# A change to a kernel

A Trainium2 kernel in Tile. Each change is traced through the code before it is run; then its result is given, and at the end why.

## The inputs

From the reference program:

~~~python
D_MODEL = 1024
BATCH = 1
SEQ = 128
DEPTH = 2
DEC_BATCH = 1
DEC_SEQ = 512
PAST_LEN = 128
GRID_W = 64
N_MOD = 9
D_FF = 2816
EPS = 1e-6
POOL_GROUPS = 4
POOL_GW = 64
POOL_W = POOL_GROUPS * POOL_GW
POOL_WINDOWS = (2, 4, 8, 16)
SGU_GROUPS = 4
SGU_GW = 64
SGU_W = SGU_GROUPS * SGU_GW
CHUNK = 128
MLA_HEADS = 8
QK_NOPE = 64
QK_ROPE = 32
V_HEAD = 64
Q_LORA = 256
KV_LORA = 128
MLA_W = MLA_HEADS * V_HEAD
ROPE_THETA = 10000.0
Q_BLOCK = 128
CONV_W = 256
CONV_K = 3
N_BRANCH = 4
IN_WIDTHS = (POOL_W, SGU_W, SGU_W, Q_LORA, KV_LORA, QK_ROPE, CONV_W, CONV_W, CONV_W)
IN_SPLITS = tuple(int(v) for v in np.cumsum(IN_WIDTHS)[:-1])
D_IN = int(sum(IN_WIDTHS))
kernel_name = 'hybrid_diffusion_parallel_mixer_step'
_drawn_inputs = setup_inputs
def setup_inputs(seed: int = 0) -> dict:
    key = jax.random.key(seed)
    ks = iter(jax.random.split(key, 40))
    def nrm(shape, scale):
        return jax.random.normal(next(ks), shape, jnp.float32) * scale
    def gain(shape):
        return 1.0 + nrm(shape, 0.02)
    D, L = D_MODEL, DEPTH
    return {
        'x_prompt': nrm((BATCH, SEQ, D), 1.0),
        'x_sample': nrm((DEC_BATCH, DEC_SEQ, D), 1.0),
        'cache_ckv': nrm((DEC_BATCH, DEPTH, PAST_LEN, KV_LORA), 1.0),
        'cache_krope': nrm((DEC_BATCH, DEPTH, PAST_LEN, QK_ROPE), 1.0),
        'c': nrm((DEC_BATCH, D), 1.0),
        'c_ctx': nrm((D,), 1.0),
        'w_mod': nrm((L, D, N_MOD * D), 0.5 * D ** -0.5),
        'b_mod': nrm((L, N_MOD * D), 0.01),
        'g_pre': gain((L, 3, D)),
        'g_post': gain((L, 3, D)),
        'w_ffn_gu': nrm((L, 2, D, 2 * D_FF), D ** -0.5),
        'w_ffn_dn': nrm((L, 2, D_FF, D), D_FF ** -0.5),
        'w_in': nrm((L, D, D_IN), D ** -0.5),
        'w_pool': nrm((L, POOL_GROUPS, POOL_GW, POOL_GW), POOL_GW ** -0.5),
        'pool_scale': gain((L, POOL_W)),
        'g_sgu': gain((L, SGU_W)),
        'w_sgu': nrm((L, SGU_GROUPS, CHUNK, CHUNK), CHUNK ** -0.5),
        'b_sgu': 1.0 + nrm((L, SGU_GROUPS, CHUNK), 0.01),
        'g_q': gain((L, Q_LORA)),
        'w_uq': nrm((L, Q_LORA, MLA_HEADS * (QK_NOPE + QK_ROPE)), Q_LORA ** -0.5),
        'g_kv': gain((L, KV_LORA)),
        'w_ukv': nrm((L, KV_LORA, MLA_HEADS * (QK_NOPE + V_HEAD)), KV_LORA ** -0.5),
        'conv_w': nrm((L, CONV_K, CONV_W), CONV_K ** -0.5),
        'w_br_pool': nrm((L, POOL_W, D), POOL_W ** -0.5),
        'w_br_sgu': nrm((L, SGU_W, D), SGU_W ** -0.5),
        'w_br_mla': nrm((L, MLA_W, D), MLA_W ** -0.5),
        'w_br_conv': nrm((L, CONV_W, D), CONV_W ** -0.5),
        'w_gate': nrm((L, D, N_BRANCH * D), D ** -0.5),
        'b_gate': nrm((L, N_BRANCH * D), 0.01),
        'w_o': nrm((L, D, D), D ** -0.5),
    }
def setup_inputs(seed=0):
    import zlib
    import numpy as np
    out = dict(_drawn_inputs(seed))
    spreads = {}
    factors = {'cache_ckv': 8.0,
     'cache_krope': 8.0,
     'b_mod': 2.977,
     'g_post': 5.329,
     'pool_scale': 8.0,
     'g_sgu': 8.0,
     'b_sgu': 8.0,
     'g_q': 8.0,
     'g_kv': 2.87,
     'b_gate': 8.0}
    for name, (base, spread) in spreads.items():
        noise = np.random.default_rng([zlib.crc32(name.encode()), seed]).standard_normal(out[name].shape)
        drawn = base * np.exp(spread * noise) if base else spread * noise
        out[name] = __import__('jax').numpy.asarray(drawn.astype(out[name].dtype))
    for name, factor in factors.items():
        out[name] = (out[name] * factor).astype(out[name].dtype)
    return out
~~~

## The kernel

This version passes the check below. Parts that the changes do not touch are left out, as marked.

~~~python
from contextlib import ExitStack
import numpy as np
import concourse.bass as bass
import concourse.tile as tile
from concourse import mybir
from concourse.masks import make_identity
F32 = mybir.dt.float32
F32R = mybir.dt.float32r
BF16 = mybir.dt.bfloat16
I32 = mybir.dt.int32
AF = mybir.ActivationFunctionType
ALU = mybir.AluOpType
AX = mybir.AxisListType
P = 128
DEPTH = 2
D = 1024
KC = 8
TP = 128
TS = 512
T = TP + TS
HW = T // 2
NJ = 22
PARTS = (8, 7, 7)
HEADS = 8
NK = TP + 128 + TS
EPS = 1e-6
SM_SCALE = 96.0 ** -0.5
PADW = 672
PO, SO = 8, 152
PTW = 5 * 256 + P
WN = 4 * NK + 2 * 1152 + 2 * PTW + T
Z_KV, Z_KR, Z_CQ, Z_ZP, Z_T, Z_C, Z_SQ = 0, T, 2 * T, 4 * T, 4 * T + 2 * PADW, 4 * T + 5 * PADW, 4 * T + 7 * PADW
LN2 = 0.6931471805599453
C_BMOD, C_GPRE, C_GPOST, C_BGATE = 0, 72, 96, 120
C_PSC, C_GSGU, C_GQ, C_GKV, C_CONV = 152, 154, 156, 158, 159
C_N = 165
IN_UNITS = ("ckv", "kr", "cq0", "cq1", "zp0", "zp1", "zc0", "zx0", "zb0",
            "zc1", "zx1", "zb1", "u0", "u1")
class Task:
    def __init__(self, name, fn, units=(), side=0, gen=(), lo="v"):
        self.name, self.fn, self.units, self.side, self.gen, self.lo = name, fn, units, side, gen, lo
class Kernel:
    def __init__(self, tc, ctx, a):
        self.tc, self.nc, self.ctx, self.a = tc, tc.nc, ctx, a
        self.n = 0
    def nm(self, s):
        self.n += 1
        return f"{s}_{self.n}"
    def setup(self):
        tc, nc, ctx, a = self.tc, self.nc, self.ctx, self.a
        pool = lambda name, bufs, **kw: ctx.enter_context(tc.tile_pool(name=name, bufs=bufs, **kw))
        self.const = pool("const", 1)
        self.slots = pool("slots", 1)
        self.wp = pool("wp", 3)
        self.tp = pool("tp", 4)
        self.psum = pool("psum", 4, space=bass.MemoryType.PSUM)
        self.dram = pool("dram", 1, space=bass.MemoryType.DRAM)
        c = self.const
        self.ones = c.tile([P, P], F32, name="ones")
        nc.vector.memset(self.ones, 1.0)
        self.ident = c.tile([P, P], F32, name="ident")
        make_identity(nc, self.ident)
        self.rsb = c.tile([P, 1], F32, name="rsb")
        nc.vector.memset(self.rsb, 0.5 * LN2 * (127.0 - 0.0430))
        self.par, self.mod, self.co = [], [], []
        for l in range(DEPTH):
            pt = c.tile([P, C_N], F32, name=f"par{l}")
            nc.scalar.dma_start(pt, a["params"][l])
            self.par.append(pt)
            self.mod.append(c.tile([P, 72, 2], F32, name=f"mod{l}"))
            self.co.append(c.tile([P, 6, KC, 2], F32, name=f"co{l}"))
        self.bg = c.tile([P, DEPTH, 32], F32, name="bg")
        for l in range(DEPTH):
            nc.vector.tensor_scalar_mul(self.bg[:, l, :], self.par[l][:, C_BGATE:C_BGATE + 32], 0.5)
        self.d_sc = self.dram.tile([P, 2, D], F32, name="d_sc")
        self.d_x = self.dram.tile([P, KC, T], F32, name="d_x")
        self.d_acc = self.dram.tile([KC, P, T], F32, name="d_acc")
    def ps(self):
        return self.psum.tile([P, 2, 512], F32, tag="ps", name=self.nm("ps"))
    def t3(self):
        return self.tp.tile([P, HW], F32, tag="t3", name=self.nm("t3"), bufs=5)
    def t6(self):
        return self.tp.tile([P, T], F32, tag="t6", name=self.nm("t6"), bufs=4)
    def s6(self):
        return self.tp.tile([P, T], F32, tag="s6", name=self.nm("s6"), bufs=3)
    def slot(self, s, dt):
        return self.slots.tile([P, KC, T], dt, tag=s, name=self.nm("slot" + s))
    def start_stream(self, tasks):
        self.plan = [(u, t.lo) for t in tasks for u in t.units]
        self.i_dma = self.i_split = self.i_get = 0
        self.raw, self.spl = {}, {}
    def unit_tile(self, w, dt, tag):
        if w > 256:
            return self.wp.tile([P, 1024], dt, tag=tag, name=self.nm(tag))[:, :w]
        return self.sp.tile([P, 256], dt, tag="s" + tag, name=self.nm("s" + tag), bufs=2 if tag == "raw" else 3)[:, :w]
    def advance(self, upto):
        nc = self.nc
        n = len(self.plan)
        while self.i_split < min(n, upto):
            while self.i_dma < min(n, self.i_split + 3):
                ap, _ = self.plan[self.i_dma]
                w = ap.shape[-1]
                if w <= 256 and self.sp is None:
                    break
                r = self.unit_tile(w, F32, "raw")
                nc.sync.dma_start(r, ap)
                self.raw[self.i_dma] = r
                self.i_dma += 1
            if self.i_split not in self.raw:
                return
            r = self.raw.pop(self.i_split)
            w = r.shape[-1]
            h = self.unit_tile(w, F32R, "wh")
            lo = self.unit_tile(w, F32R, "wl")
            self.split(h, lo, r, nc.gpsimd if self.plan[self.i_split][1] == "g" else nc.vector)
            self.spl[self.i_split] = (h, lo)
            self.i_split += 1
    def split(self, h, lo, src, eng=None):
        self.nc.scalar.copy(h, src)
        (eng or self.nc.vector).tensor_sub(lo, src, h.bitcast(F32))
    def run(self, tasks):
        self.start_stream(tasks)
        self.gens = {}
        self.sp = None
        for t in tasks:
            n = len(t.units)
            self.advance(self.i_get + n)
            ws = [self.spl.pop(self.i_get + k) for k in range(n)]
            self.i_get += n
            t.fn(*ws)
            if n:
                self.advance(self.i_get + 2)
            for _ in range(t.side):
                if self.side is not None:
                    next(self.side, None)
            for name, k in t.gen:
                for _ in range(k):
                    next(self.gens[name], None)
    def mm3(self, out, sts, mvs):
        nc = self.nc
        n = len(sts)
        for k in range(n):
            (sh, sl), (mh, ml) = sts[k], mvs[k]
            nc.tensor.matmul(out, sh, mh, start=(k == 0), stop=False)
            nc.tensor.matmul(out, sh, ml, start=False, stop=False)
            nc.tensor.matmul(out, sl, mh, start=False, stop=(k == n - 1))
    def proj(self, ps, w, nk, mv, halves=(0, 1), k0=0, first=True, last=True):
        wh, wl = w
        mh, ml = mv
        nc = self.nc
        for k in range(nk):
            ws = slice(k * P, (k + 1) * P)
            for i, (st, m) in enumerate(((wh, mh), (wh, ml), (wl, mh))):
                for hf in halves:
                    nc.tensor.matmul(ps[:, hf, :HW], st[:, ws], m[:, k0 + k, hf * HW:(hf + 1) * HW],
                                     start=(first and k == 0 and i == 0),
                                     stop=(last and k == nk - 1 and i == 2))
    def rsqrt(self, y, v, tmp):
        nc = self.nc
        nc.scalar.activation(y, v.bitcast(I32), AF.Exp, bias=self.rsb[:], scale=-0.5 * LN2 * 2.0 ** -23)
        for c in (1.5 + 1.67e-4, 1.5):
            nc.vector.scalar_tensor_tensor(tmp, y, -0.5, v, op0=ALU.mult, op1=ALU.mult)
            nc.vector.tensor_mul(tmp, tmp, y)
            nc.vector.scalar_tensor_tensor(y, tmp, c, y, op0=ALU.add, op1=ALU.mult)
    def rms_r(self, y, ssq, scale):
        nc = self.nc
        n = ssq.shape[-1]
        ps = self.ps()
        for i in range(n // HW):
            nc.tensor.matmul(ps[:, i, :HW], self.ones, ssq[:, i * HW:(i + 1) * HW], start=True, stop=True)
        v, tmp = (self.t3(), self.t3()) if n == HW else (self.t6(), self.t6())
        if n == HW:
            nc.vector.tensor_scalar(v, ps[:, 0, :HW], scale, EPS, op0=ALU.mult, op1=ALU.add)
        else:
            nc.vector.tensor_scalar(v.rearrange("p (a b) -> p a b", a=2), ps[:, :, :HW], scale, EPS,
                                    op0=ALU.mult, op1=ALU.add)
        self.rsqrt(y, v, tmp)
    def cond_silu(self):
        nc, a = self.nc, self.a
        sc = self.fp.tile([P, 2, D], F32, tag="sc", name=self.nm("sc"))
        self.sc = sc
        if self.sc_ready:
            nc.gpsimd.dma_start(sc, self.d_sc)
            return
        nc.scalar.dma_start(sc, a["cond"].partition_broadcast(P))
        th = self.fp.tile([P, 2 * D], F32, tag="th", name="th", bufs=1)
        th = th.rearrange("p (a b) -> p a b", a=2)
        nc.scalar.activation(th, sc, AF.Tanh, scale=0.5)
        nc.vector.tensor_scalar(th, th, 1.0, 0.5, op0=ALU.add, op1=ALU.mult)
        nc.vector.tensor_mul(sc, sc, th)
        nc.gpsimd.dma_start(self.d_sc, sc)
        self.sc_ready = True
    def mods(self, todo):
        nc, a = self.nc, self.a
        loads = {}
        def load(i):
            l, s, c = todo[i]
            wm = self.fp.tile([P, D], F32, tag="wm", name=self.nm("wm"), bufs=2)
            nc.gpsimd.dma_start(wm, a["w_mod"][l, s * KC + c])
            loads[i] = wm
        for i in range(len(todo)):
            if i == 0:
                load(0)
            if i + 1 < len(todo):
                load(i + 1)
            l, s, c = todo[i]
            wm = loads.pop(i)
            ch = s * KC + c
            for j in range(2):
                junk = self.fp.tile([P, D], BF16, tag="junk", name=self.nm("junk"), bufs=1)
                nc.vector.tensor_tensor_reduce(
                    junk, wm, self.sc[:, j, :], 1.0, self.par[l][:, C_BMOD + ch:C_BMOD + ch + 1],
                    ALU.mult, ALU.add, self.mod[l][:, ch, j:j + 1])
# ... lines 214 to 216 left out
    def section_done(self, l, s):
        nc = self.nc
        which, st = s % 3, s // 3
        m = self.mod[l][:, s * KC:(s + 1) * KC, :]
        if which == 1:
            g = self.par[l][:, C_GPRE + st * KC:C_GPRE + (st + 1) * KC]
            for j in range(2):
                nc.vector.scalar_tensor_tensor(self.co[l][:, st, :, j], m[:, :, j], 1.0, g,
                                               op0=ALU.add, op1=ALU.mult)
        elif which == 2:
            g = self.par[l][:, C_GPOST + st * KC:C_GPOST + (st + 1) * KC]
            for j in range(2):
                nc.vector.scalar_tensor_tensor(self.co[l][:, 3 + st, :, j], m[:, :, j],
                                               0.5 if st == 1 else 0.25, g,
                                               op0=ALU.mult, op1=ALU.mult)
    def segs(self, hf):
        return ((0, TP, 0), (TP, HW, 1)) if hf == 0 else ((HW, T, 1),)
    def chain(self, hf, post=None, pre=None, out=None):
        nc = self.nc
        s = slice(hf * HW, (hf + 1) * HW)
        if post is not None:
            l, st = post
            ge = self.co[l][:, 3 + st]
            r1 = self.R[:, s]
            self.rms_r(r1, self.ssq[:, s], 0.25 / D)
            yield
        if pre is not None:
            acc = self.acc[:, s]
        for c in range(KC):
            if post is not None:
                t = self.t3()
                nc.vector.tensor_mul(t, self.f[:, c, s], r1)
                for (b, e, cd) in self.segs(hf):
                    nc.vector.scalar_tensor_tensor(self.x[:, c, b:e], t[:, b - hf * HW:e - hf * HW],
                                                   ge[:, c, cd:cd + 1], self.x[:, c, b:e],
                                                   op0=ALU.mult, op1=ALU.add)
            if out is not None:
                nc.sync.dma_start(out[:, c, s], self.x[:, c, s])
            if pre is not None:
                if c == 0:
                    nc.scalar.activation(acc, self.x[:, c, s], AF.Square)
                else:
                    q = self.t3()
                    nc.scalar.activation(q, self.x[:, c, s], AF.Square)
                    nc.gpsimd.tensor_add(acc, acc, q)
            yield
        if pre is None:
            return
        l, st = pre
        r2 = self.R[:, s]
        self.rms_r(r2, acc, 1.0 / D)
        yield
        for c in range(KC):
            t = self.t3()
            h = self.t3()
            nc.vector.tensor_mul(t, self.x[:, c, s], r2)
            for (b, e, cd) in self.segs(hf):
                nc.scalar.activation(h[:, b - hf * HW:e - hf * HW], t[:, b - hf * HW:e - hf * HW],
                                     AF.Identity, bias=self.mod[l][:, 3 * st * KC + c, cd:cd + 1],
                                     scale=self.co[l][:, st, c, cd:cd + 1])
            self.split(self.hn[0][:, c, s], self.hn[1][:, c, s], h)
            yield
    def evac_branch(self, ps, c, hf, prev):
        nc = self.nc
        s = slice(hf * HW, (hf + 1) * HW)
        if prev:
            nc.vector.tensor_add(self.f[:, c, s], self.f[:, c, s], ps[:, hf, :HW])
        else:
            nc.scalar.copy(self.f[:, c, s], ps[:, hf, :HW])
        if c == 0:
            nc.scalar.activation(self.ssq[:, s], self.f[:, c, s], AF.Square)
        else:
            q = self.t3()
            nc.scalar.activation(q, self.f[:, c, s], AF.Square)
            nc.gpsimd.tensor_add(self.ssq[:, s], self.ssq[:, s], q)
    def boundary(self, prev, cur, post, pre):
        tasks = []
        def begin():
            prev["tail_begin"]()
            self.ssq, self.acc, self.R = self.s6(), self.s6(), self.s6()
            if pre is not None:
                if prev["hn"] is not None:
                    self.hn = prev["hn"]()
                else:
                    self.hn = (self.slot(self.hs[0], F32R), self.slot(self.hs[1], F32R))
            for hf in (0, 1):
                self.gens[hf] = self.chain(hf, post, pre, self.a["y"] if pre is None else None)
        def switch():
            prev["end"]()
            if pre is not None:
                self.h = self.hn
                cur["switch"]()
        def finish():
            for _ in self.gens[0]:
                pass
            if cur is not None:
                cur["begin"]()
        fst, snd = 1, 0
        tasks.append(Task("b_begin", begin))
        for c in range(KC):
            tasks.append(prev["tail"](c, fst))
        for c in range(KC):
            t = prev["tail"](c, snd)
            t.lo = "g" if c % 2 else "v"
            t.gen = ((fst, (1, 1, 1, 2, 2, 2, 1, 99)[c]),)
            tasks.append(t)
        tasks.append(Task("b_switch", switch))
        if cur is None:
            tasks.append(Task("b_fin", finish))
            return tasks
        for i, mk in enumerate(cur["head"]):
            t = mk(fst)
            t.lo = "g" if i % 2 else "v"
            t.gen = ((snd, (1, 3, 3, 2, 1, 99)[min(i, 5)]),)
            tasks.append(t)
        tasks.append(Task("b_fin", finish))
        for mk in cur["head"]:
            tasks.append(mk(snd))
        return tasks
    def ffn(self, l, st, mod_todo):
        a, nc = self.a, self.nc
        wg = a["w_gu"][2 * l + st // 2]
        wd = a["w_dn"][2 * l + st // 2]
        S = {}
        def begin():
            self.ph = ExitStack()
            self.fp = self.ph.enter_context(self.tc.tile_pool(name=self.nm("ffn"), bufs=1))
            self.side = None
            if mod_todo:
                self.cond_silu()
                self.side = self.mods(mod_todo)
            S["act"] = None
        def end():
            if self.side is not None:
                for _ in self.side:
                    pass
            self.side = None
            self.ph.close()
        def gate(j, jj, halves, side=0):
            def fn(w):
                if jj == 0 and S.get("part") != j:
                    S["part"] = j
                    S["act"] = [self.fp.tile([P, PARTS[0], T], F32R, tag=f"act{i}", name=self.nm("act"))
                                for i in range(2)]
                ps = self.ps()
                self.proj(ps, w, KC, self.h, halves)
                t = S["t", jj] = self.t6()
                for v, p in self.views(t, ps, halves):
                    nc.scalar.activation(v, p, AF.Tanh, scale=0.5)
                    nc.vector.scalar_tensor_tensor(v, v, 1.0, p, op0=ALU.add, op1=ALU.mult)
            return Task("gate", fn, (wg[j, 0],), side)
        def up(j, jj, halves, side=0):
            def fn(w):
                ps = self.ps()
                self.proj(ps, w, KC, self.h, halves)
                t = S["t", jj]
                for v, p in self.views(t, ps, halves):
                    nc.vector.tensor_mul(v, v, p)
                s = slice(halves[0] * HW, (halves[-1] + 1) * HW)
                self.split(S["act"][0][:, jj, s], S["act"][1][:, jj, s], t[:, s])
            return Task("up", fn, (wg[j, 1],), side)
        nhead = 3
        head = []
        for j in range(nhead):
            head.append(lambda hf, j=j: gate(j, j, (hf,)))
            head.append(lambda hf, j=j: up(j, j, (hf,)))
        mid = []
        j0 = 0
        for part, nj in enumerate(PARTS):
            for jj in range(nj):
                if j0 + jj >= nhead:
                    mid.append(gate(j0 + jj, jj, (0, 1), 1))
                    mid.append(up(j0 + jj, jj, (0, 1), 1))
            if part == len(PARTS) - 1:
                break
            for c in range(KC):
                def dn(w, c=c, part=part, nj=nj):
                    if c == 0 and part == 0:
                        self.f = self.slot(self.fs, F32)
                    ps = self.ps()
                    self.proj(ps, w, nj, S["act"])
                    fv = self.f[:, c, :].rearrange("p (a b) -> p a b", a=2)
                    if part == 0:
                        nc.scalar.copy(fv, ps[:, :, :HW])
                    else:
                        nc.vector.tensor_add(fv, fv, ps[:, :, :HW])
                mid.append(Task("down", dn, (wd[c][:, j0 * P:(j0 + nj) * P],), 1))
            j0 += nj
        def tail(c, hf):
            def fn(w):
                ps = self.ps()
                self.proj(ps, w, PARTS[-1], S["act"], (hf,))
                self.evac_branch(ps, c, hf, True)
            return Task("down2", fn, (wd[c][:, j0 * P:NJ * P],))
        return head, mid, tail, begin, end
    def views(self, t, ps, halves):
        if len(halves) == 2:
            return [(t.rearrange("p (a b) -> p a b", a=2), ps[:, :, :HW])]
        hf = halves[0]
        return [(t[:, hf * HW:(hf + 1) * HW], ps[:, hf, :HW])]
    def mixer(self, l):
        a, nc = self.a, self.nc
        par = self.par[l]
        iu = {n: a["w_in"][l, i] for i, n in enumerate(IN_UNITS)}
        M = {}
        dve, act, pool = nc.vector, nc.scalar, nc.gpsimd
        two = lambda t: t.rearrange("p (a b) -> p a b", a=2)
        def switch():
            self.ph = ExitStack()
            M["p"] = self.ph.enter_context(self.tc.tile_pool(name=self.nm("mix"), bufs=1))
            self.sp = M["p"]
            M["Z"] = M["p"].tile([P, WN], F32, tag="W", name=self.nm("Z"))
        def begin():
            pool.dma_start(self.d_x, self.x)
            sa = M["A"] = self.slots.tile([P, KC * T], F32, tag=self.xs, name=self.nm("sa"))
            M["cs"] = sa[:, KC * T - T:]
            pool.dma_start(M["cs"], a["rope"])
            M["att"] = sa[:, 2 * T + P:6 * T + P].rearrange("p (a t) -> p a t", a=4)
            sb = self.slots.tile([P, KC * T], F32R, tag=self.fs, name=self.nm("sb"))
            M["sb"] = sb
            M["cqn"] = [sb[:, i * 2 * T:(i + 1) * 2 * T].rearrange("p (a t) -> p a t", a=2) for i in range(2)]
            o = 4 * T
            M["ckvT"] = [sb[:, o + i * NK:o + (i + 1) * NK] for i in range(2)]
            for b in (0, 3):
                M["br", b] = [M["p"].tile([P, 2, T], F32R, tag=f"br{b}{i}", name=self.nm("br")) for i in range(2)]
            M["ck"], M["kr"] = sa[:, 0:NK], sa[:, NK:2 * NK]
            pool.dma_start(M["ck"][:, TP:TP + 128], a["c_ckv"][l])
            pool.dma_start(M["kr"][64:96, TP:TP + 128], a["c_kr"][l])
        def in_raw(name, o, hf):
            def fn(w):
                ps = self.ps()
                self.proj(ps, w, KC, self.h, (hf,))
                s = slice(hf * HW, (hf + 1) * HW)
                Z = M["Z"]
                act.copy(Z[:, o + s.start:o + s.stop], ps[:, hf, :HW])
                sq = {"ckv": 0, "cq0": T, "cq1": T}.get(name)
                if sq is not None:
                    d = Z[:, Z_SQ + sq + s.start:Z_SQ + sq + s.stop]
                    if name == "cq1":
                        q = self.t3()
                        act.activation(q, ps[:, hf, :HW], AF.Square)
                        pool.tensor_add(d, d, q)
                    else:
                        act.activation(d, ps[:, hf, :HW], AF.Square)
            return Task("in_" + name, fn, (iu[name],))
        def padded(buf, hf):
            if hf == 0:
                return ((slice(PO, PO + TP), slice(0, TP)), (slice(SO, SO + HW - TP), slice(TP, HW)))
            return ((slice(SO + HW - TP, SO + TS), slice(0, HW)),)
        def pads(x):
            pool.memset(x[:, 0:PO], 0.0)
            pool.memset(x[:, PO + TP:SO], 0.0)
            pool.memset(x[:, SO + TS:PADW], 0.0)
        def zp_buf(cc):
            return M["Z"][:, Z_ZP + cc * PADW:Z_ZP + (cc + 1) * PADW]
        def in_zp(cc, hf):
            def fn(w):
                ps = self.ps()
                self.proj(ps, w, KC, self.h, (hf,))
                x = zp_buf(cc)
                if hf == 1:
                    pads(x)
                for d, sl in padded(x, hf):
                    act.copy(x[:, d], ps[:, hf, sl])
            return Task("in_zp", fn, (iu[f"zp{cc}"],))
        head = [lambda hf: in_raw("ckv", Z_KV, hf), lambda hf: in_raw("kr", Z_KR, hf),
                lambda hf: in_raw("cq0", Z_CQ, hf), lambda hf: in_raw("cq1", Z_CQ + T, hf),
                lambda hf: in_zp(0, hf), lambda hf: in_zp(1, hf)]
        def norm_kv():
            Z = M["Z"]
# ... lines 487 to 489 left out
            for d, b, e in ((0, 0, TP), (TP + 128, TP, T)):
                dve.scalar_tensor_tensor(ck[:, d:d + e - b], Z[:, Z_KV + b:Z_KV + e], par[:, C_GKV:C_GKV + 1],
                                         r[:, b:e], op0=ALU.mult, op1=ALU.mult)
            self.split(M["ckvT"][0], M["ckvT"][1], ck)
            pool.dma_start(a["s_ckv"][l], ck[:, 0:TP])
            kr = M["kr"]
            rope(kr, Z[:, Z_KR:Z_KR + T], ((0, 0, TP), (TP + 128, TP, T)))
            pool.dma_start(a["s_kr"][l], kr[64:96, 0:TP])
        def norm_q():
            Z = M["Z"]
            r = self.t6()
            self.rms_r(r, Z[:, Z_SQ + T:Z_SQ + 2 * T], 1.0 / 256)
            for i in range(2):
                n = self.t6()
                dve.scalar_tensor_tensor(n, Z[:, Z_CQ + i * T:Z_CQ + (i + 1) * T], par[:, C_GQ + i:C_GQ + i + 1],
                                         r, op0=ALU.mult, op1=ALU.mult)
                self.split(M["cqn"][0][:, i, :], M["cqn"][1][:, i, :], n)
        def rope(dst, src, segs):
            t1, t2 = self.t6(), self.t6()
            cs = M["cs"]
            if len(src.shape) == 3:
                v = lambda x: x.rearrange("p (a b) -> p a b", a=2)
            else:
                v = lambda x: x
            dve.tensor_mul(v(t1)[64:96], src[96:128], v(cs)[96:128])
            dve.tensor_mul(v(t2)[64:96], src[64:96], v(cs)[64:96])
            for d, b, e in segs:
                pool.tensor_add(dst[64:96, d:d + e - b], t1[64:96, b:e], t2[64:96, b:e])
        def pooling(cc):
# ... lines 519 to 522 left out
            if cc == 0:
                pool.tensor_add(s2[64:128, 2:PADW - 1], s1[64:128, 1:PADW - 2], s1[64:128, 3:PADW])
            else:
                pool.tensor_add(s2[:, 2:PADW - 1], s1[:, 1:PADW - 2], s1[:, 3:PADW])
                pool.tensor_add(s1[:, 4:PADW - 3], s2[:, 2:PADW - 5], s2[:, 6:PADW - 1])
                pool.tensor_add(s2[64:128, 8:PADW - 7], s1[64:128, 4:PADW - 11], s1[64:128, 12:PADW - 3])
            lo, hi = PO, PADW - PO
            dve.tensor_mul(ic[0:64, lo:hi], s1[0:64, lo:hi], ic[0:64, lo:hi])
            dve.tensor_mul(ic[64:128, lo:hi], s2[64:128, lo:hi], ic[64:128, lo:hi])
            t = self.t6()
            for o, b, n in ((PO, 0, TP), (SO, TP, TS)):
                dve.tensor_sub(t[:, b:b + n], ic[:, o:o + n], x[:, o:o + n])
            self.split(M["br", 0][0][:, cc, :], M["br", 0][1][:, cc, :], t)
        def pool_out(cc):
            def fn(w):
                ps = self.ps()
                d = [M["br", 0][i][:, cc:cc + 1, :] for i in range(2)]
                self.proj(ps, [x[:, cc * P:(cc + 1) * P] for x in w], 1, d)
                t = self.t6()
                dve.tensor_scalar_mul(two(t), ps[:, :, :HW], par[:, C_PSC + cc:C_PSC + cc + 1])
                self.split(d[0][:, 0, :], d[1][:, 0, :], t)
            return Task("pool_out", fn, (a["w_pool"][l],))
        def conv_buf(i):
            return M["Z"][:, Z_C + i * PADW:Z_C + (i + 1) * PADW]
        def in_zc(w):
            ps = self.ps()
            self.proj(ps, w, KC, self.h)
            for hf in range(2):
                for d, sl in padded(None, hf):
                    act.copy(conv_buf(0)[:, d], ps[:, hf, sl])
        def in_zx(w, cc):
# ... lines 554 to 557 left out
            for hf in range(2):
                for d, sl in padded(None, hf):
                    dve.tensor_mul(x[:, d], z[:, d], ps[:, hf, sl])
            lo, hi = PO, PADW - PO
            y = z
            tap = lambda k: par[:, C_CONV + k * 2 + cc:C_CONV + k * 2 + cc + 1]
            dve.tensor_scalar_mul(y[:, lo:hi], x[:, lo - 1:hi - 1], tap(0))
            dve.scalar_tensor_tensor(y[:, lo:hi], x[:, lo:hi], tap(1), y[:, lo:hi], op0=ALU.mult, op1=ALU.add)
            dve.scalar_tensor_tensor(y[:, lo:hi], x[:, lo + 1:hi + 1], tap(2), y[:, lo:hi],
                                     op0=ALU.mult, op1=ALU.add)
        def in_zb(w, cc):
            ps = self.ps()
            self.proj(ps, w, KC, self.h)
            t = self.t6()
            for hf in range(2):
                for d, sl in padded(None, hf):
                    dve.tensor_mul(t[:, hf * HW + sl.start:hf * HW + sl.stop], conv_buf(0)[:, d], ps[:, hf, sl])
            self.split(M["br", 3][0][:, cc, :], M["br", 3][1][:, cc, :], t)
        def conv(cc):
            return [Task("in_zc", in_zc, (iu[f"zc{cc}"],)),
                    Task("in_zx", lambda w: in_zx(w, cc), (iu[f"zx{cc}"],)),
                    Task("in_zb", lambda w: in_zb(w, cc), (iu[f"zb{cc}"],))]
        def att_begin():
            W = M["p"].tile([P, WN], F32R, tag="W", name=self.nm("W"))
# ... lines 582 to 599 left out
        G = {}
        def gate(c, i):
            def fn(w):
                ps = self.ps()
                self.proj(ps, w, KC, self.h)
                G[c, i] = t = self.t6()
                act.activation(two(t), ps[:, :, :HW], AF.Tanh, scale=0.5,
                               bias=self.bg[:, l, i * KC + c:i * KC + c + 1])
            return Task("mgate", fn, (a["w_gate"][l, i, c],))
        def branch(c, i):
            def fn(*ws):
                b = self.ps()
                br = M["br", i]
                if len(ws) == 1:
                    self.proj(b, ws[0], 2, br)
                else:
                    self.proj(b, ws[0], 2, br, last=False)
                    self.proj(b, ws[1], 2, br, k0=2, first=False)
                t = G.pop((c, i))
                dve.scalar_tensor_tensor(two(t), two(t), 1.0, b[:, :, :HW], op0=ALU.add, op1=ALU.mult)
                if i == 0:
                    mg = M["mg"] = self.s6()
                    M["mt"] = t
                elif i == 3:
                    mg = M["mg"]
                    pool.tensor_add(mg, M["mt"], t)
                    pool.dma_start(self.d_acc[c], mg)
                elif i == 1:
                    mg = M["mg"] = M["acc"].pop(c)
                    pool.tensor_add(mg, mg, t)
                    load_acc(c + 2)
                else:
                    mg = M["mg"]
                    dve.tensor_add(mg, mg, t)
                    self.split(M["mh"][0][:, c, :], M["mh"][1][:, c, :], mg)
            o = {0: 0, 3: 256, 1: 512, 2: 768}[i]
            us = [a["w_br"][l, c][:, o:o + 256]]
# ... lines 637 to 639 left out
        def load_acc(c):
            if c < KC:
                M["acc"][c] = self.s6()
                nc.sync.dma_start(M["acc"][c], self.d_acc[c])
        def a_q(hp, e):
            def fn(w):
                ps = self.ps()
                self.proj(ps, w, 2, M["cqn"])
                qf = self.t6()
                act.copy(two(qf)[0:64], ps[0:64, :, :HW])
                rope(qf, ps[:, :, :HW], ((0, 0, T),))
                self.split(M["q"][0], M["q"][1], qf[0:96])
            return Task("a_q", fn, (a["w_att"][l, hp][:, e * 256:(e + 1) * 256],))
        def a_k(hp):
            def fn(w):
                wh, wl = w
                ps = self.ps()
                for hf in range(2):
                    s = slice(hf * NK // 2, (hf + 1) * NK // 2)
                    self.mm3(ps[:, hf, :NK // 2], [(wh, wl)], [(M["ckvT"][0][:, s], M["ckvT"][1][:, s])])
                for e in range(2):
                    src = ps[64 * e:64 * e + 64, :, :NK // 2]
                    khv, klv = (two(x)[0:64] for x in M["kt"][e])
                    act.copy(khv, src)
                    dve.tensor_sub(klv, src, khv.bitcast(F32))
            return Task("a_k", fn, (a["w_att"][l, hp][:, 512:640],))
        def a_v(hp):
            def fn(w):
                wh, wl = w
                for tl0, n in ((0, 4), (4, 2)):
                    ps = self.ps()
                    pv = ps.rearrange("p a (b c) -> p (a b) c", c=256)
                    for i in range(n):
                        s = slice((tl0 + i) * P, (tl0 + i + 1) * P)
                        self.mm3(pv[:, i, :P], [(M["ckvT"][0][:, s], M["ckvT"][1][:, s])], [(wh, wl)])
                    for e in range(2):
                        vh, vl = (x[:, tl0:tl0 + n, 128 * e:128 * e + 64] for x in M["v"])
                        src = pv[:, 0:n, 64 * e:64 * e + 64]
                        act.copy(vh, src)
                        dve.tensor_sub(vl, src, vh.bitcast(F32))
            return Task("a_v", fn, (a["w_att"][l, hp][:, 640:768],))
        def softmax(pt, sc, nb):
            mx = self.tp.tile([P, 3], F32, tag="mx", name=self.nm("mx"), bufs=4)
            dve.tensor_reduce(mx[:, 0:1], sc, AX.XY if nb > 1 else AX.X, ALU.max)
            dve.tensor_scalar_mul(mx[:, 0:1], mx[:, 0:1], -SM_SCALE)
            act.activation(two(pt) if nb > 1 else pt, sc, AF.Exp, bias=mx[:, 0:1], scale=SM_SCALE,
                           accum_out=mx[:, 1:2])
            dve.reciprocal(mx[:, 2:3], mx[:, 1:2])
            dve.tensor_scalar_mul(pt, pt, mx[:, 2:3])
        def pts(part):
            A = M["A"]
            return [A[:, 0:T], A[:, T:2 * T]] + ([A[:, 2 * T:2 * T + P]] if part == 0 else [])
        def a_score(hp, e, part):
            def fn():
                qh, ql = M["q"]
                kh, kl = M["kt"][e]
                pt = pts(part)
                for qi in range(2):
                    ps = self.ps()
                    b = TP + (2 * part + qi) * P
                    qs = slice(b, b + P)
                    for hf in range(2):
                        s = slice(TP + hf * HW, TP + (hf + 1) * HW)
                        self.mm3(ps[:, hf, :HW], [(qh[:, qs], ql[:, qs])], [(kh[:, s], kl[:, s])])
                    softmax(pt[qi], ps[:, :, :HW], 2)
                if part == 0:
                    ps = self.ps()
                    self.mm3(ps[:, 0, :TP], [(qh[:, :TP], ql[:, :TP])], [(kh[:, :TP], kl[:, :TP])])
                    softmax(pt[2], ps[:, 0, :TP], 1)
            return Task("a_score", fn)
        def a_tr(hp, e, part):
            def fn():
                pt = pts(part)
                pth, ptl = M["PT"]
                for j0, n in ((0, 3), (3, 2)):
                    ps = self.ps()
                    pv = ps.rearrange("p a b -> p (a b)")
                    for j in range(j0, j0 + n):
                        for qi in range(2):
                            o = (j - j0) * 256 + qi * P
                            nc.tensor.transpose(pv[:, o:o + P], pt[qi][:, j * P:(j + 1) * P], self.ident)
                    w = n * 256
                    if j0 and part == 0:
                        nc.tensor.transpose(pv[:, w:w + P], pt[2], self.ident)
                        w += P
                    b = j0 * 256
                    act.copy(pth[:, b:b + w], pv[:, :w])
                    dve.tensor_sub(ptl[:, b:b + w], pv[:, :w], pth[:, b:b + w].bitcast(F32))
            return Task("a_tr", fn)
        def a_pv(hp, e, part):
            def fn():
                pth, ptl = M["PT"]
                vh, vl = M["v"]
                vs = slice(64 * e, 64 * e + P)
                ps = self.ps()
                self.mm3(ps[:, 0, :256], [(vh[:, j + 1, vs], vl[:, j + 1, vs]) for j in range(5)],
                         [(pth[:, j * 256:(j + 1) * 256], ptl[:, j * 256:(j + 1) * 256]) for j in range(5)])
                rows = slice(64 * e, 64 * e + 64)
                b = TP + part * 256
                act.copy(M["att"][rows, hp, b:b + 256], ps[rows, 0, :256])
                if part == 0:
                    self.mm3(ps[:, 1, :P], [(vh[:, 0, vs], vl[:, 0, vs])],
                             [(pth[:, 1280:1280 + P], ptl[:, 1280:1280 + P])])
                    act.copy(M["att"][rows, hp, 0:TP], ps[rows, 1, :P])
            return Task("a_pv", fn)
        mid = conv(0)
        mid.insert(1, Task("norm_kv", norm_kv))
        mid.insert(1, Task("pooling", lambda: pooling(0)))
        mid.append(Task("norm_q", norm_q))
        c1 = conv(1)
        mid += [c1[0], pool_out(0), c1[1], Task("pooling", lambda: pooling(1)), c1[2], pool_out(1)]
        mid.append(Task("att_begin", att_begin))
        fill = []
# ... lines 753 to 760 left out
        for n, (hp, e, part) in enumerate(steps):
            f = fill[2 * n:2 * n + 2]
            mid += f[:1]
            mid.append(a_tr(hp, e, part))
            nxt = steps[n + 1] if n + 1 < len(steps) else None
            if nxt:
                mid.append(a_score(*nxt))
                if nxt[2] == 1 and nxt[1] == 1 and nxt[0] < 3:
                    mid.append(a_k(nxt[0] + 1))
            mid += f[1:]
            if nxt and nxt[2] == 1 and n + 2 < len(steps):
                mid.append(a_q(*steps[n + 2][:2]))
            mid.append(a_pv(hp, e, part))
            if e == 1 and part == 1 and hp < 3:
                mid.append(a_v(hp + 1))
        def in_u(w, cc):
            ps = self.ps()
            self.proj(ps, w, KC, self.h)
            act.copy(two(M["A"][:, cc * T:(cc + 1) * T]), ps[:, :, :HW])
        def att_end():
            W = M["p"].tile([P, WN], F32R, tag="W", name=self.nm("W"))
            M["br", 2] = [W[:, i * 4 * T:(i + 1) * 4 * T].rearrange("p (a t) -> p a t", a=4) for i in range(2)]
            o = 8 * T
            M["vn"] = [W[:, o + i * 1280:o + (i + 1) * 1280] for i in range(2)]
            for i in range(4):
                self.split(M["br", 2][0][:, i, :], M["br", 2][1][:, i, :], M["att"][:, i, :])
        def in_v(w0, w1):
            A = M["A"]
            v = A[:, 2 * T:2 * T + 1280]
            st = self.tp.tile([P, 3, 8], F32, tag="st", name=self.nm("st"), bufs=1)
            for tl0, n in ((0, 4), (4, 1)):
                ps = self.ps()
                pv = ps.rearrange("p a (b c) -> p (a b) c", c=256)
                for i in range(n):
                    s = slice((tl0 + i) * P, (tl0 + i + 1) * P)
                    ws = [(w[0][:, k * 256:(k + 1) * 256], w[1][:, k * 256:(k + 1) * 256])
                          for w in (w0, w1) for k in range(4)]
                    self.mm3(pv[:, i, :], [(self.h[0][:, k, s], self.h[1][:, k, s]) for k in range(KC)], ws)
                for i in range(n):
                    jk = self.t3()
                    act.activation(jk[:, :256], pv[:, i, :], AF.Square, accum_out=st[:, 0, tl0 + i:tl0 + i + 1])
                dve.tensor_copy(v[:, tl0 * 256:(tl0 + n) * 256], ps.rearrange("p a b -> p (a b)")[:, :n * 256])
            dve.tensor_scalar(st[:, 0, :5], st[:, 0, :5], 1.0 / 256, EPS, op0=ALU.mult, op1=ALU.add)
            self.rsqrt(st[:, 1, :5], st[:, 0, :5], st[:, 2, :5])
            for i in range(5):
                dve.tensor_scalar_mul(v[:, i * 256:(i + 1) * 256], v[:, i * 256:(i + 1) * 256], st[:, 1, i:i + 1])
            self.split(M["vn"][0], M["vn"][1], v)
        def sgu(w):
            wh, wl = w
            bt = self.t3()[:, :256].rearrange("p (a b) -> p a b", a=2)
            for g in range(4):
# ... lines 812 to 817 left out
            for cc in range(2):
                p0 = self.ps()
                pv0 = p0.rearrange("p a (b c) -> p (a b) c", c=256)
                ws = slice(cc * 256, (cc + 1) * 256)
                for i in range(5):
                    o = pv0[:, i, :] if i < 4 else pv1[:, cc, :]
                    vs = slice(i * 256 + cc * P, i * 256 + (cc + 1) * P)
                    self.mm3(o, [(vh[:, vs], vl[:, vs])], [(wh[:, ws], wl[:, ws])])
                for e in range(2):
                    r = slice(64 * e, 64 * e + 64)
# ... lines 828 to 833 left out
            M["br", 1] = [M["p"].tile([P, 2, T], F32R, tag=f"br0{i}", name=self.nm("br")) for i in range(2)]
            for cc in range(2):
                s = slice(cc * T, (cc + 1) * T)
                dve.tensor_mul(b[:, s], b[:, s], M["A"][:, s])
                self.split(M["br", 1][0][:, cc, :], M["br", 1][1][:, cc, :], b[:, s])
        def merge_begin():
            M["mh"] = [self.slot(self.xs, F32R), self.slot(self.fs, F32R)]
            M["acc"] = {}
            load_acc(0)
            load_acc(1)
        mid.append(Task("att_end", att_end))
        mid += [Task("in_u", lambda w: in_u(w, 0), (iu["u0"],)), Task("in_u", lambda w: in_u(w, 1), (iu["u1"],))]
        mid.append(Task("in_v", in_v, (a["w_v"][l, 0], a["w_v"][l, 1])))
        mid.append(gate(0, 1))
# ... lines 848 to 853 left out
        def tail_begin():
            self.f = self.slot(self.hs[0], F32)
            self.x = self.slot(self.hs[1], F32)
            pool.dma_start(self.x, self.d_x)
            xs, fs, hs = self.xs, self.fs, self.hs
            self.fs, self.xs, self.hs = hs[0], hs[1], (xs, fs)
        def tail(c, hf):
            def fn(w):
                ps = self.ps()
                self.proj(ps, w, KC, M["mh"], (hf,))
                self.evac_branch(ps, c, hf, False)
            return Task("w_o", fn, (a["w_o"][l, c],))
        def end():
            self.sp = None
            self.ph.close()
        return dict(head=head, mid=mid, tail=tail, switch=switch, begin=begin, tail_begin=tail_begin,
                    end=end, M=M)
    def build(self):
# ... lines 872 to 875 left out
        for c in range(KC):
            nc.sync.dma_start(self.x[:, c, :], a["x"][:, c, :])
        self.sc_ready = False
        self.side = None
        def start():
            ph = ExitStack()
            self.fp = ph.enter_context(self.tc.tile_pool(name="st", bufs=1))
# ... lines 883 to 891 left out
            ph.close()
        sec = lambda l, r: [(l, s, c) for s in r for c in range(KC)]
        todo = {(0, 0): sec(0, range(2, 9)), (0, 2): sec(1, range(0, 5)), (1, 0): sec(1, range(5, 9)), (1, 2): []}
        nop = lambda: None
        tasks = [Task("start", start)]
# ... lines 897 to 919 left out
def body(tc, a):
    with ExitStack() as ctx:
        with tc.manual_schedule():
            Kernel(tc, ctx, a).build()
def _rope_table():
# ... lines 925 to 927 left out
    col = np.tile(np.arange(64), rows).astype(f32)
# ... lines 929 to 939 left out
def _icnt_table():
    t = np.zeros((2, P, PADW), np.float32)
    for g, w in enumerate((2, 4, 8, 16)):
        for o, n in ((PO, TP), (SO, TS)):
            i = np.arange(n)
            cnt = np.clip(i + w - w // 2, 0, n) - np.clip(i - w // 2, 0, n)
            t[g // 2, (g % 2) * 64:(g % 2) * 64 + 64, o:o + n] = (1.0 / cnt).astype(np.float32)
    return t
def _swap32(w):
    return np.concatenate([w[..., 8:16], w[..., 0:8], w[..., 24:32], w[..., 16:24]], axis=-1)
def _units(w, m=P):
    k, n = w.shape
    return w.reshape(k // P, P, n // m, m).transpose(2, 1, 0, 3).reshape(n // m, P, k // P * m)
def _feat(v):
    return v.reshape(-1, P).T
# ... lines 955 to 1007 left out
OUTS = {"y": (P, KC, T), "s_ckv": (DEPTH, P, TP), "s_kr": (DEPTH, 32, TP)}
def kernel(**inputs):
# ... lines 1010 to 1013 left out
    for name, v in layout(inputs).items():
        arrays["in_" + name] = v
        aps[name] = nc.dram_tensor("in_" + name, v.shape, mybir.dt.from_np(v.dtype), kind="ExternalInput").ap()
    for name, shape in OUTS.items():
        aps[name] = nc.dram_tensor("out_" + name, shape, F32, kind="ExternalOutput").ap()
# ... lines 1019 to 1026 left out
~~~

## The check

Each version is built for the chip and then run in the instruction-level simulator with its race detector on. The run must end, and the outputs must be finite and agree with the reference within bounds. A version can fail by a data race, a semaphore race, a deadlock, NaN or inf, wrong values, a read of memory that it has not written, or a refusal by the build. The simulator fills memory that was never written with NaN and refuses most reads of bytes that still belong to an earlier tile. Tile gives a tile its slot at its first write; tiles of one tag take their slots in the order in which the code first writes them, while other ready work may be reordered; a deadlock over slots is found when the kernel is built.

## Change 1, to the kernel above

~~~diff
--- before.py
+++ after.py
@@ -85,51 +85,52 @@
         return self.tp.tile([P, T], F32, tag="s6", name=self.nm("s6"), bufs=3)
     def slot(self, s, dt):
         return self.slots.tile([P, KC, T], dt, tag=s, name=self.nm("slot" + s))
-    def start_stream(self, tasks):
-        self.plan = [(u, t.lo) for t in tasks for u in t.units]
-        self.i_dma = self.i_split = self.i_get = 0
-        self.raw, self.spl = {}, {}
-    def unit_tile(self, w, dt, tag):
-        if w > 256:
-            return self.wp.tile([P, 1024], dt, tag=tag, name=self.nm(tag))[:, :w]
-        return self.sp.tile([P, 256], dt, tag="s" + tag, name=self.nm("s" + tag), bufs=2 if tag == "raw" else 3)[:, :w]
-    def advance(self, upto):
+    def unit_tile(self, small, w, dt, tag):
+        if small:
+            return self.sp.tile([P, 256], dt, tag="s" + tag, name=self.nm("s" + tag),
+                                bufs=2 if tag == "raw" else 3)[:, :w]
+        return self.wp.tile([P, 1024], dt, tag=tag, name=self.nm(tag))[:, :w]
+    def advance(self, small, upto):
         nc = self.nc
-        n = len(self.plan)
-        while self.i_split < min(n, upto):
-            while self.i_dma < min(n, self.i_split + 3):
-                ap, _ = self.plan[self.i_dma]
-                w = ap.shape[-1]
-                if w <= 256 and self.sp is None:
-                    break
-                r = self.unit_tile(w, F32, "raw")
+        st = self.streams[small]
+        plan = st["plan"]
+        n = len(plan)
+        if small and self.sp is None:
+            return
+        while st["split"] < min(n, upto):
+            while st["dma"] < min(n, st["split"] + (2 if small else 3)):
+                ap = plan[st["dma"]][0]
+                r = self.unit_tile(small, ap.shape[-1], F32, "raw")
                 nc.sync.dma_start(r, ap)
-                self.raw[self.i_dma] = r
-                self.i_dma += 1
-            if self.i_split not in self.raw:
-                return
-            r = self.raw.pop(self.i_split)
+                st["raw"].append(r)
+                st["dma"] += 1
+            r = st["raw"].pop(0)
             w = r.shape[-1]
-            h = self.unit_tile(w, F32R, "wh")
-            lo = self.unit_tile(w, F32R, "wl")
-            self.split(h, lo, r, nc.gpsimd if self.plan[self.i_split][1] == "g" else nc.vector)
-            self.spl[self.i_split] = (h, lo)
-            self.i_split += 1
+            h = self.unit_tile(small, w, F32R, "wh")
+            lo = self.unit_tile(small, w, F32R, "wl")
+            self.split(h, lo, r, nc.gpsimd if plan[st["split"]][1] == "g" else nc.vector)
+            st["out"].append((h, lo))
+            st["split"] += 1
     def split(self, h, lo, src, eng=None):
         self.nc.scalar.copy(h, src)
         (eng or self.nc.vector).tensor_sub(lo, src, h.bitcast(F32))
     def run(self, tasks):
-        self.start_stream(tasks)
+        small = lambda u: u.shape[-1] <= 256
+        self.streams = [dict(plan=[(u, t.lo) for t in tasks for u in t.units if small(u) == k],
+                             dma=0, split=0, get=0, raw=[], out=[]) for k in (False, True)]
         self.gens = {}
         self.sp = None
         for t in tasks:
-            n = len(t.units)
-            self.advance(self.i_get + n)
-            ws = [self.spl.pop(self.i_get + k) for k in range(n)]
-            self.i_get += n
+            ws = []
+            for u in t.units:
+                st = self.streams[small(u)]
+                st["get"] += 1
+                self.advance(small(u), st["get"])
+                ws.append(st["out"].pop(0))
             t.fn(*ws)
-            if n:
-                self.advance(self.i_get + 2)
+            if t.units:
+                for k in (True, False):
+                    self.advance(k, self.streams[k]["get"] + 2)
             for _ in range(t.side):
                 if self.side is not None:
                     next(self.side, None)
~~~

### Trace

1. Hunks in order.
 - `start_stream` goes; `unit_tile` takes a `small` flag. Tags unchanged: `raw`/`wh`/`wl` in `wp` (3 slots each), `sraw` (2), `swh`, `swl` (3 each) in `self.sp`.
 - `advance(small, upto)` works on one of two streams. DMA lookahead is 2 units for small and 3 for big. The small stream returns early when `self.sp is None`.
 - `raw` and `spl` dictionaries become lists `raw` and `out`, popped at 0.
 - `run` builds two plans, takes each unit from its stream, and after a task with units advances both streams to `get + 2`.
 No PSUM bank, semaphore, engine or operand shape is edited.

2. Which units are small? `_units` gives k//P*m columns, so a w_in unit with 1024 rows and m=128 is 1024 wide, and proj with KC=8 reads 1024 columns. `wd[c]` parts are 8*128=1024 or 7*128=896. `sgu` reads to column 512. All are big. Small: `w_pool[l]` (pool_out reads columns up to 256), `w_att` slices of 256 and 128, `w_br` slices of 256. So small units belong only to the mixer, and the small plan lists one mixer's units, then the next mixer's, with no gap. Lists are indexed by bool: `self.streams[False]` is big, built for k=False first. That agrees.

3. Does each task receive its own units? Plan order is task order, then unit order, filtered by width. `run` increments `get`, advances to it, pops `out[0]`. First trip, big: get=1, DMAs of units 0, 1, 2, split 0, pop 0; after fn, advance to 3 splits units 1 and 2. A two-unit task such as `in_v` pops two in order. The association holds.

4. Can the big slots lock? After a task, `get + 2` leaves the last used unit plus two ahead, against 3 slots of `wh` and `wl`. The split of unit get+1 takes the slot of unit get-2, whose matmuls were issued before. For `in_v`, both units are consumed by fn before the next splits. Raw: with split=s, DMAs reach s+2, which is three slots; the DMA of s+3 comes after split s is issued. This closes by the counts.

5. Can the small slots lock within one mixer? Raw: DMAs reach split+1, two tiles for two `sraw` slots. Split: at most the last unit plus two ahead, three `swh`. Branch i=2 appears to take two units (`branch` handles `len(ws)` of 2; the line completing its list is left out): both lie in `out` already, and the next two are split only after fn. Closed inside a mixer.

6. Who creates the first small tiles? `switch` sets `self.sp = M["p"]`, then allocates the `W` tile. The first head task afterwards (`in_ckv`, a big unit) ends with `self.advance(True, 0 + 2)`. `sp` is set, so units 0 and 1, both `w_pool[0]`, are loaded and split. They are used in `pool_out(0)` and `pool_out(1)`, in the same pool. Legal, only earlier than before.

7. What does the small stream do at the end of layer 0's mixer? Layer 0's last small units are the last `w_br` units; the order of the merge tasks is partly left out, but any order ends before the `w_o` tails. Let N0 be the count of layer 0's small units. After that last task, get=N0 and `self.advance(True, N0 + 2)` runs. The bound `n = len(plan)` covers the whole task list. If the list holds both layers, as `todo` with keys (1, 0) and (1, 2) and one `tasks` list indicate (the rest of `build` is left out), then n > N0+2.

8. Does the guard stop it? `if small and self.sp is None: return` stops only once `end` has run `self.sp = None`. `end` is called from `switch` in `boundary`, after all sixteen `tail` tasks. So `sp` is still layer 0's `M["p"]`, and units N0 and N0+1, which are `w_pool[1]` twice, receive `sraw`, `swh` and `swl` tiles there. They stay in `st["out"]`.
 The removed code had one combined plan: after the last `w_br` came sixteen 1024-wide `w_o` units, and a lookahead of 2 splits and 3 DMAs could not reach layer 1's `w_pool`. Splitting the stream removes that distance.

9. Follow those tiles. `end` does `self.ph.close()` on layer 0's mix pool. Next come layer 0's second ffn, then layer 1's first ffn, each opening an `ffn` pool. Only in layer 1's mixer does `pool_out(0)` pop `out[0]` and run `self.proj(ps, [x[:, cc * P:(cc + 1) * P] for x in w], 1, d)`, reading `swh` and `swl` of the closed pool. A tile is released only after all its accessors, so these releases wait for layer 1's `pool_out` matmuls.

10. Does a tile in between need those bytes? The first tags of the mix pool are `W`, with WN = 3072+2304+2816+640 = 8832 floats = 35328 bytes, then `sraw` 2*1024, `swh` 3*1024, `swl` 3*1024: up to 43520 if placed in order of first appearance. The ffn pool holds `act0` and `act1` of 8*640*4 = 20480 bytes each, beside `sc` 8192, `wm` 2*4096 and `junk` 2048. In creation order `act0` is 18432 to 38912 and `act1` 38912 to 59392, so they cover the small slots. Exact addresses are the allocator's, but the pools take turns over the same space, and layer 1's mix pool wants it again.

11. Close the cycle. The first write of layer 0's second-ffn `act` tiles needs the release of the layer 0 `swh`/`swl` tiles. That release needs layer 1's `pool_out` matmuls. Those need layer 1's `Z` and `h`, which come from the ffn that needs `act`. The Trainium skill also states that matmuls start and complete in program order, and the ffn's `proj` on `act` is issued first. Neither side can proceed.

12. Could it surface otherwise? If the close freed the bytes regardless of later readers, `act` would overwrite the weights, and `pool_out` would read another tile's data or be refused. That is the lesser alternative, since releases follow all accessors. At layer 1's end `n` bounds the plan, so nothing repeats there.

13. Forecast: operands, widths and slot counts within a mixer hold up. The certain fault, on every schedule, is the small lookahead crossing from layer 0's mixer into layer 1's while the old pool is still `self.sp`. The resulting tiles outlive their pool, and the ffn between waits for a release that waits for it: a deadlock, expected while the kernel is built.

Verdict before the run: it deadlocks (chance of passing: 4 in 100).

### Result

The version deadlocked.

~~~text
DeadlockException: Deadlock detected!
Tile raw_1580_11242 (needed by I-11243, InstDMACopy from kernel.py::104) is waiting for a slot of tag 'raw' of pool 'wp' (bufs=3); all of that tag's slots are held by raw_1538_11053, raw_1563_11143, raw_1570_11189.
If the tiles on a line above must be live at the same time, raise bufs= for their tag or give some of them another tag.
  line 1020, in kernel: with tile.TileContext(nc) as tc:
~~~

## Trying a fix

Steps 8 to 11 found it: layer 1 weights enter layer 0's closing pool. The waiting raw_1580_11242 and holders raw_1538_11053, raw_1563_11143 and raw_1570_11189 are wide units of the following ffn, stuck behind its blocked writes. More `bufs=3` slots would not help; lookahead must end per mixer.

~~~diff
--- before.py
+++ after.py
@@ -95,7 +95,7 @@
         st = self.streams[small]
         plan = st["plan"]
-        n = len(plan)
         if small and self.sp is None:
             return
+        n = self.s_end if small else len(plan)
         while st["split"] < min(n, upto):
             while st["dma"] < min(n, st["split"] + (2 if small else 3)):
@@ -427,4 +427,5 @@
             M["p"] = self.ph.enter_context(self.tc.tile_pool(name=self.nm("mix"), bufs=1))
             self.sp = M["p"]
+            self.s_end = (l + 1) * len(self.streams[True]["plan"]) // DEPTH
             M["Z"] = M["p"].tile([P, WN], F32, tag="W", name=self.nm("Z"))
         def begin():
~~~

Both DMA and split lookahead now stop at the current mixer's last small unit, and `switch` raises the bound only with the new pool open. Slot counts and space stay the same. The division rests on one task list with equally many small units in both mixers, which the printed code makes likely. A hidden later fault remains possible, but layer 0's mixer was evidently passed. Chance of passing: 88 in 100.

The patched version passed the check.

The pass confirms that ending the small lookahead at each mixer cures the fault, for the check alone, since the patched version was not run on a chip. It does not isolate each link from the small tiles to the stalled `raw` splits. The message gives the `raw` tiles by number alone, so that they are units of the following ffn, and that layer 0's mixer was passed, is inferred. The patch guessed that left-out lines of `build` put equal small counts in one list, and the pass bears this out. It gives up only the early loading of layer 1's first small units; both streams stay. The bound could also be kept in each stream's dictionary in `run`.

## Why change 1 failed

The deciding rule is in step 9: a tile is released only after all its accessors, whatever pool has been closed. A lookahead must therefore end with the phase whose pool holds its tiles, where a later pool on the same bytes has to be used before those tiles are read. Before the change, the sixteen wide `w_o` units lay between the two mixers' small units in the single plan, and a lookahead of a few units could not cross them.

On a chip. The build stops while the instructions are being ordered, so no program exists and nothing reaches a chip.

The trace in hindsight. The forecast was right; steps 7 to 9 decided it. Step 11 says the `act` write "needs the release of the layer 0" small tiles: likely, but the message names only `raw` in `wp`. Step 4 closed `raw` by counting one stream's own order; that count holds, and the message shows all three slots held, which fits splits that stall. Step 10's byte sums for the mix pool recount correctly, but its creation order for the ffn pool is false. `cond_silu` creates `sc`, the first `gate` creates `act0` and `act1`, and `mods` creates `wm` and `junk` only later, when a `mid` task first advances `side`. Laid out in that order, after `sc` they would lie at 8192 to 28672 and 28672 to 49152, so `act1` alone would cover the small slots; the conclusion stands, and the addresses remain a guess, as the step says. Steps 5 and 7 rested partly on left-out lines of `branch`, of the merge tasks in `mixer` and of `build`. The pass of the patched version, whose `// DEPTH` would starve a plan of one mixer, settles that the plan spans both layers.

To carry over. When one prefetch plan is split into separate streams, check whether a stream's lookahead can now reach past the phase whose pool holds its tiles, because units of the other stream no longer lie between.
